# A change to a kernel

A Trainium2 kernel in raw Bass. Each change is traced through the code before it is run; then its result is given, and at the end why.

## The inputs

From the reference program:

~~~python
D_MODEL = 1024
BATCH = 1
SEQ = 256
DEPTH = 1
DEC_BATCH = 8
DEC_SEQ = 1
PAST_LEN = 2048
PAGE_SIZE = 128
N_META = 16
D_POOL = D_MODEL // 2
N_POOL_GROUPS = 4
POOL_GROUP = D_POOL // N_POOL_GROUPS
POOL_WINDOWS = (2, 4, 8, 16)
POOL_BUF = max(POOL_WINDOWS) - 1
D_CONV = D_MODEL // 2
CONV_WIDTH = 3
CONV_BUF = CONV_WIDTH - 1
D_IN_PROJ = D_POOL + 3 * D_CONV + 2 * D_MODEL
N_EXPERTS = 32
TOP_K = 4
D_FF = D_MODEL
SWIGLU_LIMIT = 7.0
SWIGLU_ALPHA = 1.702
MOE_BLOCK = 128
RMS_EPS = 1e-5
kernel_name = 'hybrid_pool_shortconv_moe_step'
_drawn_inputs = setup_inputs
def setup_inputs(seed: int = 0) -> dict:
    key = jax.random.key(seed)
    ks = jax.random.split(key, 24)
    n = jax.random.normal
    f32 = jnp.float32
    return {
        'x_prompt': n(ks[0], (BATCH, SEQ, D_MODEL), f32),
        'x_sample': n(ks[1], (DEC_BATCH, DEC_SEQ, D_MODEL), f32),
        'state_pool': n(ks[2], (DEPTH, DEC_BATCH, POOL_BUF, D_POOL), f32),
        'state_conv': n(ks[3], (DEPTH, DEC_BATCH, CONV_BUF, D_CONV), f32),
        'meta_tokens': n(ks[4], (N_META, D_MODEL), f32),
        'g_mix': 1.0 + 0.01 * n(ks[5], (DEPTH, D_MODEL), f32),
        'w_in': n(ks[6], (DEPTH, D_MODEL, D_IN_PROJ), f32) * D_MODEL ** -0.5,
        'w_pool_grp': n(ks[7], (DEPTH, N_POOL_GROUPS, POOL_GROUP, POOL_GROUP), f32) * POOL_GROUP ** -0.5,
        'pool_scale': 1.0 + 0.02 * n(ks[8], (DEPTH, D_POOL), f32),
        'w_pool_up': n(ks[9], (DEPTH, D_POOL, D_MODEL), f32) * D_POOL ** -0.5,
        'w_conv': n(ks[10], (DEPTH, CONV_WIDTH, D_CONV), f32) * CONV_WIDTH ** -0.5,
        'w_conv_out': n(ks[11], (DEPTH, D_CONV, D_MODEL), f32) * D_CONV ** -0.5,
        'w_o': n(ks[12], (DEPTH, D_MODEL, D_MODEL), f32) * D_MODEL ** -0.5,
        'g_ffn': 1.0 + 0.01 * n(ks[13], (DEPTH, D_MODEL), f32),
        'w_router': n(ks[14], (DEPTH, D_MODEL, N_EXPERTS), f32) * D_MODEL ** -0.5,
        'b_router': 0.01 * n(ks[15], (DEPTH, N_EXPERTS), f32),
        'w_gu': n(ks[16], (DEPTH, N_EXPERTS, D_MODEL, 2 * D_FF), f32) * D_MODEL ** -0.5,
        'b_gu': 0.01 * n(ks[17], (DEPTH, N_EXPERTS, 2 * D_FF), f32),
        'w_down': n(ks[18], (DEPTH, N_EXPERTS, D_FF, D_MODEL), f32) * D_FF ** -0.5,
        'b_down': 0.01 * n(ks[19], (DEPTH, N_EXPERTS, D_MODEL), f32),
        'g_final': 1.0 + 0.01 * n(ks[20], (D_MODEL,), f32),
    }
def setup_inputs(seed=0):
    import zlib
    import numpy as np
    out = dict(_drawn_inputs(seed))
    spreads = {}
    factors = {'b_gu': 8.0, 'b_down': 8.0, 'g_final': 5.868}
    for name, (base, spread) in spreads.items():
        noise = np.random.default_rng([zlib.crc32(name.encode()), seed]).standard_normal(out[name].shape)
        drawn = base * np.exp(spread * noise) if base else spread * noise
        out[name] = __import__('jax').numpy.asarray(drawn.astype(out[name].dtype))
    for name, factor in factors.items():
        out[name] = (out[name] * factor).astype(out[name].dtype)
    return out
~~~

## The kernel

This version passes the check below. Parts that the changes do not touch are left out, as marked.

~~~python
from contextlib import ExitStack
import concourse.bass as bass
from concourse import mybir
ALU = mybir.AluOpType
ACT = mybir.ActivationFunctionType
AXX = mybir.AxisListType.X
F32 = mybir.dt.float32
F32R = mybir.dt.float32r
BF16 = mybir.dt.bfloat16
I32 = mybir.dt.int32
U32 = mybir.dt.uint32
P = 128
D = 1024
KT = D // P
HALF = 512
CH = HALF // P
META, PROMPT, SAMPLE = 16, 256, 8
TOK = PROMPT + SAMPLE
COLS = META + TOK
NT = 3
WINDOWS = (2, 4, 8, 16)
PBUF, CBUF, CW = 15, 2, 3
E, TOPK = 32, 4
SLOTS = 64
ROUNDS = -(-TOK // SLOTS)
ITEMS = ROUNDS * E
LIMIT, ALPHA, EPS = 7.0, 1.702, 1e-5
PARTS_AT = (0, 32, 64)
ORDER = (2, 0, 1)
BD_AT = (32, 64, 96)
AHEAD = 6
WIN_SLOTS = 6
LAST_BANKS = (6, 0, 2)
# ... lines 34 to 40 stand in the diff
RANK_BANKS = (6, 4, 6)
COUNT_BANK = 7
TURN_BANKS = ((5, 6), (7, 0))
def build(nc, x_prompt, x_sample, state_pool, state_conv, meta_tokens, g_mix, w_in, w_pool_grp, pool_scale,
          w_pool_up, w_conv, w_conv_out, w_o, g_ffn, w_router, b_router, w_gu, b_gu, w_down, b_down, g_final,
          y_prompt, y_sample, new_pool_prompt, new_conv_prompt, new_pool_sample, new_conv_sample):
    with ExitStack() as ctx:
        def sb(name, shape, dt=F32):
            return ctx.enter_context(nc.sbuf_tensor(name, shape, dt))
        def sem(name):
            return ctx.enter_context(nc.semaphore(name))
        with nc.sbuf_tensor("win_low", [P, WIN_SLOTS, 2 * D], F32R) as win_low, \
                nc.sbuf_tensor("win_high", [P, 2, 2 * D], F32R) as win_high, \
                nc.sbuf_tensor("h_high", [P, KT, COLS], F32R) as h_high, \
                nc.sbuf_tensor("values", [P, 10880 - KT * COLS], F32), \
                nc.sbuf_tensor("cb_high", [P, CH, TOK], F32R) as cb_high, \
                nc.sbuf_tensor("pa_low", [P, CH, TOK], F32R) as pa_low, \
                nc.sbuf_tensor("cb_low", [P, CH, TOK], F32R) as cb_low, \
                nc.sbuf_tensor("between", [P, 14336 - 10880 - 3 * CH * TOK], F32), \
                nc.sbuf_tensor("pa_high", [P, CH, TOK], F32R) as pa_high, \
                nc.sbuf_tensor("end_of_ring", [P, 8 * 2 * D - 14336 - CH * TOK], F32), \
                nc.sbuf_tensor("h_low", [P, KT, COLS], F32R) as h_low, \
                nc.sbuf_tensor("rest_of_half", [P, CH * D - KT * COLS], F32), \
                nc.sbuf_tensor("pool_low", [P, CH, D], F32R) as pool_low:
            pass
        with nc.sbuf_tensor("first_slots", [P, 4, 2 * D], F32), \
                nc.sbuf_tensor("wo_high_1", [P, KT, HALF], F32R) as wo_high_1, \
                nc.sbuf_tensor("wo_low_1", [P, KT, HALF], F32R) as wo_low_1, \
                nc.sbuf_tensor("second_slots", [P, 7, 2 * D], F32), \
                nc.sbuf_tensor("m_low", [P, KT, PROMPT], F32R) as m_low, \
                nc.sbuf_tensor("wo_low_0", [P, KT, HALF], F32R) as wo_low_0, \
                nc.sbuf_tensor("wo_high_0", [P, KT, HALF], F32R) as wo_high_0:
# ... lines 73 to 76 left out
        with nc.sbuf_tensor("m_high", [P, 7, HALF], F32R) as m_high:
            pass
        XP = sb("XP", [P, 7, D], BF16)
# ... lines 80 to 97 left out
        with nc.sbuf_tensor("rest_high", [P, HALF], F32) as rest_high, \
                nc.sbuf_tensor("rest_low", [P, HALF], F32) as rest_low:
            pass
        y_high = sb("y_high", [P, HALF], F32R)
        y_low = sb("y_low", [P, HALF], F32R)
# ... lines 103 to 107 left out
        PS = ctx.enter_context(nc.psum_tensor("PS", [P, 8, HALF], F32))
        hgu = work[:, 0:1024]
        sig = work[:, 1024:1536]
        act_last = work[:, HALF:2 * HALF].rearrange("p (j h s) -> p j h s", j=CH, h=2)
# ... lines 112 to 141 left out
        samp_second = sb("samp_second", [SAMPLE, D], BF16)
# ... lines 143 to 148 left out
        rests = {(2, 0): rest_high[:], (2, 1): rest_low[:],
# ... lines 150 to 159 left out
        below_small = sb("below_small", [P, P], BF16)
# ... lines 161 to 180 left out
        pool_high = by_rows(win_low[:, 4:6, :])
        conv_out = by_rows(gu_ring[:, 0:2, :])
        conv_low = by_rows(win_low[:, 0:2, :])
        conv_high = by_rows(win_low[:, 2:4, :])
        win_landed = [sem(f"win_landed{s}") for s in range(WIN_SLOTS)]
        x_landed = [sem(f"x_landed{t}") for t in range(NT)]
        gmix_landed = sem("gmix_landed")
        rows_landed = sem("rows_landed")
        grp_landed = sem("grp_landed")
        up_landed = sem("up_landed")
        convout_landed = sem("convout_landed")
        wo_landed = [sem(f"wo_landed{h}") for h in range(2)]
        late_landed = sem("late_landed")
        consts = sem("consts")
        rows_turned = sem("rows_turned")
        rows_kept = sem("rows_kept")
        squared = sem("squared")
        rooted = sem("rooted")
        meaned = sem("meaned")
        normed = sem("normed")
        first_part = sem("first_part")
# ... lines 202 to 207 stand in the diff
        win_rounded = sem("win_rounded")
        win_ready = sem("win_ready")
        z_done = sem("z_done")
        z_kept = sem("z_kept")
        cv_done = sem("cv_done")
        dve = sem("dve")
        cb_ready = sem("cb_ready")
        pm_ready = sem("pm_ready")
        tails_turned = sem("tails_turned")
        tails_kept = sem("tails_kept")
        grp_done = sem("grp_done")
        pa_ready = sem("pa_ready")
        branches = sem("branches")
        up_rounded = sem("up_rounded")
        up_split = sem("up_split")
        pa_rounded = sem("pa_rounded")
        pa_split = sem("pa_split")
        cb_rounded = sem("cb_rounded")
        cb_split = sem("cb_split")
        convout_rounded = sem("convout_rounded")
        convout_split = sem("convout_split")
# ... lines 229 to 239 left out
        resid = sem("resid")
        x2_turned = sem("x2_turned")
        x2_kept = sem("x2_kept")
# ... lines 243 to 245 left out
        pick_early = sem("pick_early")
# ... lines 247 to 250 left out
        mask_ready = sem("mask_ready")
        ranks = sem("ranks")
# ... lines 253 to 303 left out
        def _(sp):
# ... lines 305 to 327 left out
            def load_wo(h):
                sp.dma_start(wo_half[h], w_o[0].rearrange("(k p) n -> p k n", p=P)[:, :, HALF * h:HALF * h + HALF]
# ... lines 330 to 339 left out
            def load_down(e, h, dynamic):
                rows = slice(HALF * h, HALF * h + HALF)
# ... lines 342 to 410 left out
            for q in range(CH):
                h, j = q // 2, 2 * (q % 2)
                sp.dma_start(down_last[:, 2 * q:2 * q + 2, :],
                             w_down[0, E - 1, HALF * h:HALF * h + HALF, :].rearrange("(p j) n -> p j n", j=CH
# ... lines 415 to 419 left out
                sp.wait_ge(fin, t + 1)
                sp.dma_start(y_prompt[0, t * P:(t + 1) * P, :], Y[:, t, :]).then_inc(stored, 16)
            sp.wait_ge(fin, 3)
            sp.dma_start(y_sample[:, 0, :], Y[0:SAMPLE, 2, :]).then_inc(stored, 16)
            sp.wait_ge(stored, 16 * 9)
        @block.gpsimd
        def _(pool):
            nc.gpsimd.memset(ident[:], 0.0).then_inc(consts, 1)
            nc.gpsimd.memset(below[:], 1.0).then_inc(consts, 1)
            nc.gpsimd.memset(table[:], -1.0).then_inc(consts, 1)
            nc.gpsimd.iota(scr_a.bitcast(I32)[:, 0:2 * SLOTS], pattern=[[0, 2], [1, SLOTS]], base=0,
                           channel_multiplier=0).then_inc(consts, 1)
            pool.wait_ge(consts, 4)
            nc.gpsimd.memset(table[:, :, NT:2 * NT], 0.0).then_inc(consts, 1)
            nc.gpsimd.affine_select(out=ident[:], in_=ident[:], compare_op=ALU.not_equal, fill=1.0, base=0,
                                    pattern=[[-1, P]], channel_multiplier=1).then_inc(consts, 1)
            nc.gpsimd.affine_select(out=below[:], in_=below[:], compare_op=ALU.is_gt, fill=0.0, base=0,
                                    pattern=[[1, P]], channel_multiplier=-1).then_inc(consts, 1)
            nc.gpsimd.tensor_copy(slot_no[:], scr_a.bitcast(I32)[:, 0:2 * SLOTS]).then_inc(consts, 1)
            for k in range(KT):
                pool.wait_ge(m_rounded, k + 1)
# ... lines 441 to 446 stand in the diff
            act.dma_start(Y[0:SAMPLE, 2, :], x_sample[:, 0, :]).then_inc(x_landed[2], 16)
            act.dma_start(Y[SAMPLE:SAMPLE + META, 2, :], meta_tokens).then_inc(x_landed[2], 16)
            nc.scalar.preload_act_table(ACT.Sqrt)
            def sum_squares(t, rows, squares):
                nc.scalar.activation(squares, Y[rows, t, :], ACT.Square,
                                     accum_out=stat[rows, 0, t:t + 1]).then_inc(squared, 1)
            act.wait_ge(dve, 3)
            for t in range(NT):
                rows = slice(0, P if t < 2 else SAMPLE + META)
                act.wait_ge(x_landed[t], 16 if t < 2 else 32)
                sum_squares(t, rows, XN1[rows, t, :])
                act.wait_ge(squared, t + 1)
                nc.scalar.activation(stat[rows, 2, t:t + 1], stat[rows, 0, t:t + 1], ACT.Sqrt, scale=1.0 / D,
                                     bias=eps[rows, :]).then_inc(rooted, 1)
            def by_chunk(block, half):
                return block.rearrange("p (k n) -> p k n", k=KT)[:, :, P * half:P * half + P]
            def round_half(half):
                act.wait_ge(win_landed[0], 16)
                nc.scalar.activation(by_chunk(win_high[:, 0, :], half), by_chunk(gu_ring[:, 0, :], half),
                                     ACT.Copy).then_inc(win_rounded, 1)
            def round_block(b):
# ... lines 468 to 480 left out
            def keep_z(n):
                if n < 12:
                    dst, cols = ((uT, COLS), (cT, COLS), (bT, TOK))[n // 4]
                    act.wait_ge(z_done, n + 1)
                    nc.scalar.activation(dst[:, n % 4, :], PS[:, n % 4, 0:cols], ACT.Copy).then_inc(z_kept, 1)
# ... lines 486 to 558 left out
            def root(n, t, squares):
                rows = slice(0, P if t < 2 else SAMPLE)
# ... lines 561 to 563 left out
            def half_squares(n, t, h):
                rows = slice(0, P if t < 2 else SAMPLE)
                if h:
                    act.wait_ge(meaned, 1 + ORDER.index(t))
                nc.scalar.activation(junk[rows, 0:HALF], Y[rows, t, HALF * h:HALF * h + HALF], ACT.Square,
                                     accum_out=stat[rows, 0, t:t + 1]).then_inc(squared, 1)
                if h:
                    act.wait_ge(squared, NT + n + 1)
                    nc.scalar.activation(stat[rows, 2, t:t + 1], stat[rows, 0, t:t + 1], ACT.Sqrt, scale=1.0 / D,
                                         bias=stat[rows, 1, t:t + 1]).then_inc(rooted, 1)
            def part(n, t, h):
                rows = slice(0, P if t < 2 else SAMPLE)
                cols = slice(HALF * h, HALF * h + HALF)
                dst = XP[:, t, cols] if t < 2 else XP[0:SAMPLE, 6, cols]
                nc.scalar.activation(dst, Y[rows, t, cols], ACT.Copy, scale=stat[rows, 3, t:t + 1]
                                     ).then_inc(first_part, 1)
            def next_part(n, t, h):
                rows = slice(0, P if t < 2 else SAMPLE)
                cols = slice(HALF * h, HALF * h + HALF)
                dst = XP[:, 2 + t, cols] if t < 2 else XP[PARTS_AT[1]:PARTS_AT[1] + SAMPLE, 6, cols]
                nc.scalar.activation(dst, rests[(t, h)][rows, :], ACT.Copy).then_inc(second_part, 1)
            def keep_turned(n, t, h):
                act.wait_ge(x2_turned, n + 1)
                if t < 2:
                    nc.scalar.activation(x2T[:, CH * h:CH * h + CH, P * t:P * t + P],
                                         PS[:, TURN_BANKS[t][h], :].rearrange("p (k t) -> p k t", k=CH),
                                         ACT.Copy).then_inc(x2_kept, 1)
                else:
                    nc.scalar.activation(x2T[:, :, 2 * P:TOK],
                                         PS[:, 4, 0:KT * SAMPLE].rearrange("p (k t) -> p k t", k=KT),
                                         ACT.Copy).then_inc(x2_kept, 1)
            act.wait_ge(resid, 1)
            for h in range(2):
                half_squares(h, 2, h)
            keep_turned(0, 2, None)
            act.wait_ge(resid, 2)
            half_squares(2, 0, 0)
            act.wait_ge(resid, 3)
            half_squares(3, 1, 0)
# ... lines 603 to 619 stand in the diff
            act.wait_ge(resid, 5)
            half_squares(5, 1, 1)
            act.wait_ge(normed, 6)
            for h in range(2):
                part(4 + h, 1, h)
            for h in range(2):
                act.wait_ge(first_rest, 5 + h)
                next_part(4 + h, 1, h)
            act.wait_ge(shifted, 1)
            nc.scalar.activation(ex, ex, ACT.Exp).then_inc(exped, 1)
            def back(i, way=spread, gate=slot_gate, bank=4):
                act.wait_ge(spread_turned, i + 1)
                nc.scalar.activation(way[:].rearrange("p t s -> p (t s)"), PS[:, bank, 0:NT * P],
                                     ACT.Copy).then_inc(spread_ready, 1)
                nc.scalar.activation(gate[:], PS[:, bank, NT * P:NT * P + 1], ACT.Copy).then_inc(spread_ready, 1)
            def high(i, gate=slot_gate, bank=4):
                act.wait_ge(down_used, 4 * i + 4)
                act.wait_ge(spread_ready, 2 * i + 2)
                nc.scalar.activation(y_high[:], PS[:, bank, :], ACT.Copy, scale=gate[:]).then_inc(high_ready, 1)
            def sigmoid(i):
                act.wait_ge(g_ready, i + 1)
                nc.scalar.activation(sig, hgu[:, 0:HALF], ACT.Sigmoid, scale=ALPHA).then_inc(sig_ready, 1)
            def keep_gate(i, first, before=0):
# ... lines 643 to 647 left out
                nc.scalar.activation(hgu[:, 0:HALF], PS[:, 0, :], ACT.Copy).then_inc(gate_kept, 1)
# ... lines 649 to 656 left out
            for t in range(NT):
                cols = P if t < 2 else SAMPLE
                nc.scalar.activation(GT[t][:, 0:cols], PS[0:E, 4, P * t:P * t + cols], ACT.Copy).then_inc(gt_kept, 1)
# ... lines 660 to 676 left out
        def _(pe):
# ... lines 678 to 683 left out
            for t in range(NT):
                pe.wait_ge(normed, 1 + t)
# ... lines 686 to 693 left out
            def turn_small_rows():
# ... lines 695 to 701 left out
                for c in range(16):
                    cols = bgu_rows[:, HALF * (c // CH):HALF * (c // CH) + HALF].rearrange("e (p j) -> e j p", j=CH)
                    last = nc.tensor.transpose(PS[:, 5, E * c:E * c + E], cols[:, c % CH, :], ident[0:E, 0:E])
# ... lines 705 to 713 left out
            for n in range(NCHUNK):
# ... lines 715 to 720 left out
                w_high, w_low = (part.rearrange("p (k n) -> p k n", k=KT)
                                 for part in (win_high[:, b % 2, :], win_low[:, b % WIN_SLOTS, :]))
                parts = ((w_high, h_high), (w_high, h_low), (w_low, h_high))
                def product(k, part, first, final):
                    w, h = parts[part]
                    return mm(PS[:, n % 4, 0:COLS - lo], w[:, k, P * (n % 2):P * (n % 2) + P], h[:, k, lo:COLS],
                              start=first, stop=final)
                if n < 2:
                    for part in range(3):
                        pe.wait_ge(*((win_rounded, n + 1), (h_ready, 6), (win_ready, n + 1))[part])
                        if part == 0:
                            pe.wait_ge(h_rounded, 6)
                        for k in range(KT):
                            last = product(k, part, k == 0 and part == 0, k == KT - 1 and part == 2)
                else:
                    pe.wait_ge(win_ready, b + 2)
                    for k in range(KT):
                        for part in range(3):
                            last = product(k, part, k == 0 and part == 0, k == KT - 1 and part == 2)
# ... lines 740 to 758 left out
            def branch(n, m, weights, values):
                parts = tuple(zip(weights, values))
                for k in range(CH):
                    for part, (w, x) in enumerate(parts):
                        last = mm(PS[:, 4 + n % 4, 0:TOK], w[:, k, P * m:P * m + P], x[:, k, :],
                                  start=(k == 0 and part == 0), stop=(k == CH - 1 and part == 2))
# ... lines 765 to 819 left out
            def count(at, lhsT, t, start, stop):
                return mm(PS[:, RANK_BANKS[at] if at < NT else COUNT_BANK, E * at:E * at + E], lhsT, mask_small[:, t, :], start=start, stop=stop)
            def fill(n):
                for _ in range(n):
                    mm(PS[:, 3, :], ones[:], XP[:, 0, 0:HALF], start=True, stop=True)
# ... lines 825 to 833 left out
                              stop=(k == KT - 1))
            last.then_inc(wo_done, 1)
            out_highs(1, 0)
            out_highs(0, 1)
            pe.wait_ge(resid, 1)
            turn_samples()
            out_lows(0, 0)
            out_lows(1, 0)
            pe.wait_ge(wr_ready, 1)
            pe.wait_ge(x2_kept, 1)
            route_rows(2)
            out_lows(0, 1)
            out_highs(1, 1, range(0, 2))
            pe.wait_ge(resid, 2)
            turn_rows(0, 0)
            out_highs(1, 1, range(2, 4))
            pe.wait_ge(resid, 3)
            turn_rows(1, 0)
            out_highs(1, 1, range(4, 6))
            pe.wait_ge(resid, 4)
            turn_rows(0, 1)
# ... lines 855 to 864 stand in the diff
            pe.wait_ge(resid, 5)
            turn_rows(1, 1)
            pe.wait_ge(mask_ready, 2)
            count(0, ones[:], 2, True, False)
# ... lines 869 to 875 stand in the diff
                m, q = divmod(k, 2)
                for n, (part, t) in enumerate(parts):
                    last = mm(PS[:, 5, SLOTS * k:SLOTS * k + SLOTS],
# ... lines 879 to 889 stand in the diff
                last = count(3, ones[:], t, n == 0, n == NT - 1)
            last.then_inc(counted, 1)
            pe.wait_ge(pick_ready, 1)
            for k in range(KT):
                last = mm(PS[:, 5, SLOTS * k:SLOTS * k + SLOTS], by_row(P, 1, k), pick_first[:], start=False,
                          stop=(k == KT - 1))
            last.then_inc(gathered, 1)
            fill(2)
            def turn_gates():
                pe.wait_ge(mask_ready, 4)
                for t in range(NT):
                    rows = P if t < 2 else SAMPLE
                    last = nc.tensor.transpose(PS[0:E, 4, P * t:P * t + rows], G[0:rows, t, :], ident[0:rows, 0:rows])
                last.then_inc(gt_turned, 1)
            def gather():
                for k in range(KT):
                    last = gather_parts(k, ((0, 0), (2, 0), (4, 0), (1, 1), (3, 1), (5, 1), (6, 2)), True, True)
                last.then_inc(gathered, 1)
            def scatter(t, way=spread, bank=6, bias=False):
                halves = [(h, slice(SLOTS * h, SLOTS * h + SLOTS)) for h in range(2)]
                if bias:
                    for h, _ in halves:
                        mm(PS[:, bank + h, :], GT[t], bdown_rows[t][:, HALF * h:HALF * h + HALF],
# ... lines 913 to 923 left out
            def gate_up(i, u, landed, two_before, bias=None):
                pe.wait_ge(xg_ready, i + 1)
                for k in range(KT):
# ... lines 927 to 929 left out
                    for b in range(2):
                        for h in range(2):
                            last = mm(PS[SLOTS * h:SLOTS * h + SLOTS, b, :], XgT[:, k, :],
                                      w[:, D * b + HALF * h:D * b + HALF * h + HALF],
# ... lines 934 to 945 left out
            def down(i, weights=down_ring, landed=None, bank=4, before=None, acts=actT[:]):
                pe.wait_ge(spread_ready, 2 * i + 2)
                pe.wait_ge(act_ready, i + 1)
                for f in range(KT):
# ... lines 950 to 953 left out
                    for h in range(2):
                        last = mm(PS[SLOTS * h:SLOTS * h + SLOTS, bank, :], acts[:, f % 4, f // 4, :],
                                  weights[:, f, HALF * h:HALF * h + HALF], start=(f == 0), stop=(f == KT - 1))
# ... lines 957 to 960 left out
                            pe.wait_ge(low_ready, before + 1)
                        scatter(f // 2, spread, LAST_BANKS[f // 2])
            def turn(i):
                pe.wait_ge(gate_kept, i + 1)
                by_j = hgu.rearrange("s (b p j) -> s b j p", b=2, j=CH)
                for j in range(CH):
                    last = nc.tensor.transpose(PS[:, 2, P * j:P * j + P], by_j[:, 0, j, :], ident[:])
                last.then_inc(gate_turned, 1)
                pe.wait_ge(up_kept, i + 1)
                for j in range(CH):
                    last = nc.tensor.transpose(PS[:, 3, P * j:P * j + P], by_j[:, 1, j, :], ident[:])
                last.then_inc(up_turned, 1)
            def item(i, u, landed, before=None, two_before=None, bias=None):
                gate_up(i, u, landed, two_before, bias)
                if before is not None:
                    way_back(before)
                pe.wait_ge(pick_ready, i + 2)
                gather()
                if before is not None:
                    down(before)
                turn(i)
# ... lines 982 to 988 stand in the diff
            pe.wait_ge(more_ready, 1)
            more = pe.value_load(more_sb[0:1, 0:1], min_val=0, max_val=ROUNDS - 1)
            with pe.Fori(0, more * (E // 2) + (E // 2 - 3)) as pair:
                item(2 * pair + 2, 0, 16 * pair + 48, 2 * pair + 1, 2 * pair)
                item(2 * pair + 3, 1, 16 * pair + 48, 2 * pair + 2, 2 * pair + 1)
            def from_end(n):
                return more * E + (E - n)
            last, before, two_before = from_end(1), from_end(2), from_end(3)
            landed = more * (8 * E) + (8 * E + 16)
            pe.wait_ge(gt_kept, NT + 1)
            pe.wait_ge(late_landed, 80)
            item(from_end(4), 0, more * (8 * E) + 8 * E, from_end(5), from_end(6), bias=0)
            item(two_before, 1, more * (8 * E) + 8 * E, from_end(4), from_end(5), bias=1)
            item(before, 0, landed, two_before, from_end(4), bias=2)
            gate_up(last, 1, landed, two_before)
            way_back(before)
            turn(last)
            down(before)
            way_back(last, 5)
            pe.wait_ge(added, more * (3 * E) + (3 * (E - 3) + 4))
# ... lines 1009 to 1014 left out
        def _(v):
            tt, ts, stt = nc.vector.tensor_tensor, nc.vector.tensor_scalar, nc.vector.scalar_tensor_tensor
            count = [0]
            def step(ins):
                count[0] += 1
                ins.then_inc(dve, 1)
                v.wait_ge(dve, count[0])
            def mark(ins):
                count[0] += 1
                ins.then_inc(dve, 1)
            def done():
                v.wait_ge(dve, count[0])
# ... lines 1027 to 1029 left out
            mark(nc.vector.memset(XP[:, 6, :], 0.0))
# ... lines 1031 to 1041 left out
            def rstd(n, tiles):
                ts(stat[:, 1, tiles], stat[:, 0, tiles], 1.0 / D, EPS, ALU.mult, ALU.add).then_inc(meaned, 1)
                v.wait_ge(rooted, n + 1)
                step(nc.vector.reciprocal(stat[:, 3, tiles], stat[:, 2, tiles]))
            done()
            for t in range(NT):
                rows = slice(0, P if t < 2 else SAMPLE + META)
                v.wait_ge(rooted, t + 1)
                step(nc.vector.reciprocal(stat[rows, 3, t:t + 1], stat[rows, 2, t:t + 1]))
                if t == 0:
                    v.wait_ge(gmix_landed, 16)
                stt(XN1[rows, t, :], Y[rows, t, :], stat[rows, 3, t:t + 1], g_mix_all[rows, :], ALU.mult,
                    ALU.mult).then_inc(normed, 1)
            def by_chunk(block, half):
                return block.rearrange("p (k n) -> p k n", k=KT)[:, :, P * half:P * half + P]
            def low_half(half):
                v.wait_ge(win_rounded, half + 1)
                tt(by_chunk(win_low[:, 0, :], half), by_chunk(gu_ring[:, 0, :], half),
                   by_chunk(win_high[:, 0, :], half).bitcast(F32), ALU.subtract).then_inc(win_ready, 1)
            def low_block(b):
                v.wait_ge(win_rounded, b + 2)
                tt(win_low[:, b % WIN_SLOTS, :], gu_ring[:, b % WIN_SLOTS, :],
                   win_high[:, b % 2, :].bitcast(F32), ALU.subtract).then_inc(win_ready, 1)
            for n, (turned, high, rest) in enumerate(zip(turned_pieces(), h_pieces(h_high), h_pieces(h_low))):
                v.wait_ge(h_rounded, n + 1 if n < 4 else 6)
                tt(rest, turned, high.bitcast(F32), ALU.subtract).then_inc(h_ready, 1)
# ... lines 1068 to 1070 left out
            def up_rest(half):
                v.wait_ge(up_rounded, half + 1)
                rows = slice(2 * half, 2 * half + 2)
                tt(pool_low[:, rows, :], pool_up[:, rows, :], pool_high[:, rows, :].bitcast(F32), ALU.subtract
                   ).then_inc(up_split, 1)
            def convout_rest(half):
                v.wait_ge(convout_rounded, half + 1)
                rows = slice(2 * half, 2 * half + 2)
                tt(conv_low[:, rows, :], conv_out[:, rows, :], conv_high[:, rows, :].bitcast(F32), ALU.subtract
                   ).then_inc(convout_split, 1)
            end = META + PROMPT
            def pooling(g, w):
                src, span, bufs = uT[:, g, :], 1, [scr_a, scr_b]
                while span < w:
                    dst = bufs[0]
                    lo = 2 * span - 1
                    step(tt(dst[:, lo:end], src[:, lo:end], src[:, lo - span:end - span], ALU.add))
                    src, span, bufs = dst, 2 * span, bufs[::-1]
                step(stt(pmT[:, g, 0:PROMPT], src[:, META:end], 1.0 / w, uT[:, g, META:end], ALU.mult,
                         ALU.subtract))
                step(nc.vector.tensor_reduce(scr_a[:, 0:SAMPLE], poolT[:, g, :, PBUF + 1 - w:PBUF], AXX, ALU.add))
                step(tt(scr_a[:, 0:SAMPLE], scr_a[:, 0:SAMPLE], uT[:, g, end:COLS], ALU.add))
                stt(pmT[:, g, PROMPT:TOK], scr_a[:, 0:SAMPLE], 1.0 / w, uT[:, g, end:COLS], ALU.mult,
                    ALU.subtract).then_inc(pm_ready, 1)
                v.wait_ge(pm_ready, g + 1)
            def gated_value(c):
                v.wait_ge(z_done, 13 + c)
                tt(cvT[:, c, :], PS[:, c, 0:COLS], cT[:, c, :], ALU.mult).then_inc(cv_done, 1)
            def convolution(c):
# ... lines 1100 to 1104 left out
                step(ts(accs, convT[:, c, :, 0], tap[0], None, ALU.mult))
                mark(stt(acc, cv[:, META - 1:end - 1], tap[1], acc, ALU.mult, ALU.add))
                step(stt(accs, convT[:, c, :, 1], tap[1], accs, ALU.mult, ALU.add))
                mark(stt(acc, cv[:, META:end], tap[2], acc, ALU.mult, ALU.add))
                step(stt(accs, cv[:, end:COLS], tap[2], accs, ALU.mult, ALU.add))
                tt(cbT[:, c, :], scr_a[:, 0:TOK], bT[:, c, :], ALU.mult).then_inc(cb_ready, 1)
                v.wait_ge(cb_ready, c + 1)
            for b in range(NCHUNK // 2):
# ... lines 1113 to 1132 left out
                if b == 13:
                    v.wait_ge(pa_rounded, 1)
                    tt(pa_low[:], paT, pa_high[:].bitcast(F32), ALU.subtract).then_inc(pa_split, 1)
                    up_rest(1)
                    v.wait_ge(cb_rounded, 1)
                    tt(cb_low[:], cbT, cb_high[:].bitcast(F32), ALU.subtract).then_inc(cb_split, 1)
            v.wait_ge(z_kept, 28)
            for m in range(KT):
                v.wait_ge(pooled, m + 1)
                tt(gatesT[:, m, :], PS[:, 4 + m % 4, 0:TOK], gatesT[:, m, :], ALU.mult).then_inc(gated, 1)
                if m in (1, 3):
                    convout_rest(m // 2)
            for m in range(KT):
                v.wait_ge(branches, m + 1)
                v.wait_ge(gated, m + 1)
                step(tt(scr_a[:, 0:TOK], PS[:, 4 + m % 4, 0:TOK], gatesT[:, KT + m, :], ALU.mult))
                tt(mT[:, m, :], gatesT[:, m, 0:PROMPT], scr_a[:, 0:PROMPT], ALU.add).then_inc(summed, 1)
                tt(mT_samp[:, m, :], gatesT[:, m, PROMPT:TOK], scr_a[:, PROMPT:TOK], ALU.add).then_inc(mixed, 1)
                v.wait_ge(mixed, m + 1)
            mark(nc.vector.memset(ones[:], 1.0))
            mark(nc.vector.tensor_copy(below_small[:], below[:]))
# ... lines 1154 to 1162 left out
            tt(wr[:], wr[:], g_ffn_cols.unsqueeze(2).to_broadcast([P, KT, E]), ALU.mult).then_inc(wr_ready, 1)
            done()
            def wo_rest(h, j):
                v.wait_ge(wo_done, 1)
                v.wait_ge(wo_rounded, 2 * h + j + 1)
                ks = slice(4 * j, 4 * j + 4)
                tt(wo_low[h][:, ks, :], wo_half[h][:, ks, :], wo_high[h][:, ks, :].bitcast(F32), ALU.subtract
                   ).then_inc(wo_split, 1)
            def residual(t, h):
                if t < 2:
                    v.wait_ge(wo_done, 2 * h + t + 2)
                    cols = slice(HALF * h, HALF * h + HALF)
                    tt(Y[:, t, cols], PS[:, 2 * t + h, :], Y[:, t, cols], ALU.add).then_inc(resid, 1)
                else:
                    v.wait_ge(samp_staged, 4)
                    tt(Y[0:SAMPLE, 2, :], samp_stage, Y[0:SAMPLE, 2, :], ALU.add).then_inc(resid, 1)
            def half_mean(n, t):
                rows = slice(0, P if t < 2 else SAMPLE)
                v.wait_ge(squared, NT + (1, 3, 4)[n])
                ts(stat[rows, 1, t:t + 1], stat[rows, 0, t:t + 1], 1.0 / D, EPS, ALU.mult, ALU.add).then_inc(meaned, 1)
            def norm(n, t):
                rows = slice(0, P if t < 2 else SAMPLE)
                v.wait_ge(rooted, 4 + n)
                nc.vector.reciprocal(stat[rows, 3, t:t + 1], stat[rows, 2, t:t + 1]).then_inc(normed, 1)
                v.wait_ge(normed, 4 + n)
            def keep_rest(n, t, h):
                rows = slice(0, P if t < 2 else SAMPLE)
                cols = slice(HALF * h, HALF * h + HALF)
                src = XP[:, t, cols] if t < 2 else XP[0:SAMPLE, 6, cols]
                v.wait_ge(first_part, n + 1)
# ... lines 1193 to 1208 stand in the diff
                step(stt(logits[rows, t, 0:E], PS[rows, LOGIT_BANKS[t], E * t:E * t + E], stat[rows, 3, t:t + 1], br_all[rows, :],
                         ALU.mult, ALU.add))
                step(nc.vector.max(sought[rows, t, :], logits[rows, t, 0:E]))
                step(nc.vector.memset(sought[rows, t, TOPK:8], MARK))
                step(nc.vector.match_replace(others[rows, t, :], sought[rows, t, :], logits[rows, t, :], GONE))
                tt(mask_small[rows, t, :], others[rows, t, 0:E], logits[rows, t, 0:E], ALU.not_equal
                   ).then_inc(mask_ready, 1)
            def place(t):
                rows = slice(0, P if t < 2 else SAMPLE)
                step(stt(pos1[rows, t, :], PS[rows, RANK_BANKS[t], E * t:E * t + E], 1.0, mask_small[rows, t, :], ALU.add, ALU.mult))
                step(ts(table[rows, 0:E, t], pos1[rows, t, :], -1.0, None, ALU.add))
                if t == 2:
                    for at in PARTS_AT[1:]:
                        mark(nc.vector.tensor_copy(table[at:at + SAMPLE, 0:E, NT - 1], table[0:SAMPLE, 0:E, NT - 1]))
                    done()
            def first_pick(t, n):
                v.wait_ge(ranks, n)
                if t == 2:
                    place(2)
                    return tt(pick[:, 2, :], slot_no[:, 0:SLOTS], table[:, 0, 2:3].to_broadcast([P, SLOTS]), ALU.is_equal)
                return stt(pick[:, t, :], slot_no[:, 0:SLOTS], PS[:, RANK_BANKS[t], E * t:E * t + 1],
                           mask_small[:, t, 0:1].to_broadcast([P, SLOTS]), ALU.is_equal, ALU.mult)
            wo_rest(0, 0)
            wo_rest(0, 1)
            residual(2, None)
            half_mean(0, 2)
            wo_rest(1, 0)
            wo_rest(1, 1)
            norm(0, 2)
            residual(0, 0)
            half_mean(1, 0)
            residual(1, 0)
            half_mean(2, 1)
            top_mask(0, 2)
            residual(0, 1)
# ... lines 1244 to 1264 stand in the diff
            tt(first_scale[:], mask_small[:, 1, 0:1], stat[:, 3, 1:2], ALU.mult).then_inc(scale_ready, 1)
            v.wait_ge(scale_ready, 1)
            v.wait_ge(ranks, 3)
            stt(pick_first[:], slot_no[:, 0:SLOTS], PS[:, RANK_BANKS[1], E:E + 1],
                first_scale[:].to_broadcast([P, SLOTS]), ALU.is_equal, ALU.mult).then_inc(pick_ready, 1)
            def keep_gathered(count):
                v.wait_ge(gathered, count)
                tt(XgT[:], PS[:, 5, :].rearrange("p (k s) -> p k s", k=KT),
                   g_ffn_cols.unsqueeze(2).to_broadcast([P, KT, SLOTS]), ALU.mult).then_inc(xg_ready, 1)
            tt(ex, logits[:, :, 0:E], sought[:, :, 0:1].to_broadcast([P, NT, E]), ALU.subtract).then_inc(shifted, 1)
            keep_rest(4, 1, 0)
            keep_rest(5, 1, 1)
            keep_gathered(1)
            place(0)
            place(1)
            def fill_slots(r):
                step(ts(table[:, E * r:E * r + E, 0:NT].rearrange("p e t -> p t e"), pos1, -1.0 - SLOTS * r, None,
                        ALU.add))
                for at in PARTS_AT[1:]:
                    mark(nc.vector.tensor_copy(table[at:at + SAMPLE, E * r:E * r + E, NT - 1],
                                               table[0:SAMPLE, E * r:E * r + E, NT - 1]))
                done()
            def make_pick(i):
# ... lines 1288 to 1292 left out
                tt(pick[:], slot_no[:, 0:SLOTS].unsqueeze(1).to_broadcast([P, NT, SLOTS]),
                   cur[:].unsqueeze(2).to_broadcast([P, NT, SLOTS]), ALU.is_equal).then_inc(pick_ready, 1)
            def make_twice(i):
# ... lines 1296 to 1299 left out
                tt(pick_twice[:], slot_no[:].unsqueeze(1).to_broadcast([P, NT, 2 * SLOTS]),
# ... lines 1301 to 1303 left out
            for h in range(2):
                keep_third(4 + h, 1, h)
            v.wait_ge(exped, 1)
            step(tt(ex, ex, mask_small[:], ALU.mult))
            step(nc.vector.tensor_reduce(exs, ex, AXX, ALU.add))
            step(ts(exs, exs, 0.5, None, ALU.max))
            step(nc.vector.reciprocal(exs, exs))
            tt(G, ex, exs.unsqueeze(2).to_broadcast([P, NT, E]), ALU.mult).then_inc(mask_ready, 1)
            v.wait_ge(mask_ready, 4)
            for r in range(ROUNDS):
                if r:
                    fill_slots(r)
                for t in range(NT):
                    rows = slice(0, P if t < 2 else SAMPLE)
# ... lines 1318 to 1320 left out
            step(nc.vector.tensor_reduce(most, PS[:, COUNT_BANK, NT * E:NT * E + E], AXX, ALU.max))
            step(tt(over, bounds, most.to_broadcast([P, ROUNDS - 1]), ALU.is_lt))
            step(nc.vector.tensor_reduce(most, over, AXX, ALU.add))
# ... lines 1324 to 1327 left out
            def add_rows(i, t, bank=6):
                rows = slice(0, P if t < 2 else SAMPLE)
                v.wait_ge(scattered, 3 * i + (t + 1))
                tt(Y[rows, t, :].rearrange("p (h n) -> p h n", h=2), PS[rows, bank:bank + 2, :],
                   Y[rows, t, :].rearrange("p (h n) -> p h n", h=2), ALU.add).then_inc(added, 1)
            gate, up = hgu[:, 0:HALF], hgu[:, HALF:2 * HALF]
            def biased(b, e):
                bias = bias_gu[:, e, b, :, :].rearrange("p j h -> p (j h)") if type(e) is int else \
                    bias_gu[:, bass.ds(e, 1), b, :, :].rearrange("p a j h -> p (a j h)")
                tt(hgu[:, HALF * b:HALF * b + HALF].rearrange("p (c s) -> p c s", s=SLOTS),
                   PS[:, 2 + b, :].rearrange("p (c s) -> p c s", s=SLOTS),
                   bias.unsqueeze(2).to_broadcast([P, 8, SLOTS]), ALU.add).then_inc((g_biased, u_biased)[b], 1)
            def swiglu(i, e, acts=actT[:]):
# ... lines 1341 to 1353 left out
                tt(acts.rearrange("p j h s -> p (j h s)"), up, sig, ALU.mult).then_inc(act_ready, 1)
            def low_part(i, gate=slot_gate, bank=4):
                v.wait_ge(high_ready, i + 1)
                stt(y_low[:], PS[:, bank, :], gate[:], y_high[:].bitcast(F32), ALU.mult,
                    ALU.subtract).then_inc(low_ready, 1)
# ... lines 1359 to 1394 left out
            for t in range(NT):
                rows = slice(0, P if t < 2 else SAMPLE)
                v.wait_ge(squared, 3 * NT + t + 1)
                rstd(6 + t, slice(t, t + 1))
# ... lines 1399 to 1403 left out
_OUTS = [((1, PROMPT, D), 'float32'), ((SAMPLE, 1, D), 'float32'), ((1, 1, PBUF, HALF), 'float32'),
         ((1, 1, CBUF, HALF), 'float32'), ((1, SAMPLE, PBUF, HALF), 'float32'), ((1, SAMPLE, CBUF, HALF), 'float32')]
# ... lines 1406 to 1422 left out
~~~

## The check

Each version is built for the chip and then run in the instruction-level simulator with its race detector on. The run must end, and the outputs must be finite and agree with the reference within bounds. A version can fail by a data race, a semaphore race, a deadlock, NaN or inf, wrong values, a read of memory that it has not written, or a refusal by the build. The simulator fills memory that was never written with NaN and refuses most reads of bytes that still belong to an earlier tile.

## Change 1, to the kernel above

~~~diff
--- before.py
+++ after.py
@@ -34,7 +34,7 @@
 NCHUNK = 32
 WARM = (16, 2, 2, 6)
 EW = E + 8 - TOPK
-FILL = (4, 6)
+FILL = 2
 MARK = -1e38
 GONE = -3e38
 LOGIT_BANKS = (1, 2, 4)
@@ -202,6 +202,8 @@
         first_rest = sem("first_rest")
         second_part = sem("second_part")
         third_part = sem("third_part")
+        samp_moved = sem("samp_moved")
+        samp_third = sem("samp_third")
         x_turned = sem("x_turned")
         h_rounded = sem("h_rounded")
         h_ready = sem("h_ready")
@@ -441,6 +443,16 @@
                 nc.gpsimd.tensor_tensor(out=m_low[:, k, :].rearrange("p (t n) -> p t n", t=2),
                                         in0=mT[:, k, :].rearrange("p (t n) -> p t n", t=2),
                                         in1=m_high_of(k).bitcast(F32), op=ALU.subtract).then_inc(m_split, 1)
+            for h in range(2):
+                cols = slice(HALF * h, HALF * h + HALF)
+                pool.wait_ge(second_part, h + 1)
+                nc.gpsimd.tensor_copy(samp_second[:, cols], XP[PARTS_AT[1]:PARTS_AT[1] + SAMPLE, 6, cols]
+                                      ).then_inc(samp_moved, 1)
+                pool.wait_ge(samp_moved, h + 1)
+                pool.wait_ge(first_rest, h + 1)
+                nc.gpsimd.tensor_tensor(out=XP[PARTS_AT[2]:PARTS_AT[2] + SAMPLE, 6, cols],
+                                        in0=rests[(2, h)][0:SAMPLE, :], in1=samp_second[:, cols], op=ALU.subtract
+                                        ).then_inc(samp_third, 1)
         @block.scalar
         def _(act):
             act.dma_start(Y[:, 1, :], x_prompt[0, P:2 * P, :]).then_inc(x_landed[1], 16)
@@ -603,17 +615,17 @@
             act.wait_ge(normed, 4)
             for h in range(2):
                 part(h, 2, h)
+            act.wait_ge(resid, 4)
+            half_squares(4, 0, 1)
             keep_turned(1, 0, 0)
             keep_turned(2, 1, 0)
+            act.wait_ge(normed, 5)
+            part(2, 0, 0)
+            part(3, 0, 1)
+            keep_turned(3, 0, 1)
             for h in range(2):
                 act.wait_ge(first_rest, h + 1)
                 next_part(h, 2, h)
-            act.wait_ge(resid, 4)
-            half_squares(4, 0, 1)
-            keep_turned(3, 0, 1)
-            act.wait_ge(normed, 5)
-            part(2, 0, 0)
-            part(3, 0, 1)
             for h in range(2):
                 act.wait_ge(first_rest, 3 + h)
                 next_part(2 + h, 0, h)
@@ -855,10 +867,10 @@
             pe.wait_ge(x2_kept, 2)
             route_rows(0, range(0, 4))
             out_highs(1, 1, range(6, 8)).then_inc(wo_high_read, 1)
+            pe.wait_ge(mask_ready, 1)
+            count(2, below_small[:], 2, True, True).then_inc(ranks, 1)
             out_lows(1, 1, range(0, 4))
             pe.wait_ge(x2_kept, 4)
-            pe.wait_ge(mask_ready, 1)
-            count(2, below_small[:], 2, True, True).then_inc(ranks, 1)
             route_rows(0, range(4, 8))
             out_lows(1, 1, range(4, 8))
             route_rows(1, range(0, 4))
@@ -869,7 +881,7 @@
             count(0, below_small[:], 0, False, True).then_inc(ranks, 1)
             count(1, ones[:], 2, True, False)
             count(1, ones[:], 0, False, False)
-            fill(FILL[0])
+            fill(FILL)
             pe.wait_ge(x2_last_kept, 1)
             route_rows(1, range(4, 8))
             def gather_parts(k, parts, first, final):
@@ -879,11 +891,11 @@
                               XP[:, part, 2 * P * m:2 * P * m + 2 * P].rearrange("t (p r) -> t r p", r=2)[:, q, :],
                               pick[:, t, :], start=(first and n == 0), stop=(final and n == len(parts) - 1))
                 return last
-            pe.wait_ge(third_part, 4)
+            pe.wait_ge(samp_third, 2)
+            pe.wait_ge(third_part, 2)
             pe.wait_ge(pick_early, 2)
             for k in range(KT):
                 gather_parts(k, ((0, 0), (2, 0), (4, 0), (6, 2)), k == 0, False)
-            fill(FILL[1])
             pe.wait_ge(mask_ready, 3)
             count(1, below_small[:], 1, False, True).then_inc(ranks, 1)
             for n, t in enumerate(ORDER):
@@ -982,7 +994,7 @@
             gate_up(0, 0, 32, None)
             turn_gates()
             pe.wait_ge(pick_ready, 2)
-            pe.wait_ge(third_part, 6)
+            pe.wait_ge(third_part, 4)
             gather()
             turn(0)
             item(1, 1, 32, 0)
@@ -1193,16 +1205,10 @@
                 stt(rests[(t, h)][rows, :], Y[rows, t, cols], stat[rows, 3, t:t + 1], src, ALU.mult, ALU.subtract
                     ).then_inc(first_rest, 1)
             def keep_third(n, t, h):
-                rows = slice(0, P if t < 2 else SAMPLE)
                 cols = slice(HALF * h, HALF * h + HALF)
                 v.wait_ge(second_part, n + 1)
                 v.wait_ge(first_rest, n + 1)
-                if t < 2:
-                    tt(XP[:, 4 + t, cols], rests[(t, h)], XP[:, 2 + t, cols], ALU.subtract).then_inc(third_part, 1)
-                else:
-                    step(nc.vector.tensor_copy(samp_second[:, cols], XP[PARTS_AT[1]:PARTS_AT[1] + SAMPLE, 6, cols]))
-                    tt(XP[PARTS_AT[2]:PARTS_AT[2] + SAMPLE, 6, cols], rests[(t, h)][rows, :], samp_second[:, cols],
-                       ALU.subtract).then_inc(third_part, 1)
+                tt(XP[:, 4 + t, cols], rests[(t, h)], XP[:, 2 + t, cols], ALU.subtract).then_inc(third_part, 1)
             def top_mask(n, t):
                 rows = slice(0, P if t < 2 else SAMPLE)
                 v.wait_ge(logits_done, n + 1)
@@ -1244,21 +1250,19 @@
             for h in range(2):
                 keep_rest(h, 2, h)
             norm(1, 0)
+            keep_rest(2, 0, 0)
+            keep_rest(3, 0, 1)
             v.wait_ge(mask_ready, 1)
             first_pick(2, 1).then_inc(pick_early, 1)
-            keep_rest(2, 0, 0)
-            keep_rest(3, 0, 1)
             top_mask(1, 0)
             residual(1, 1)
-            for h in range(2):
-                keep_third(h, 2, h)
+            keep_third(2, 0, 0)
             v.wait_ge(x2_turned, 5)
             nc.vector.tensor_copy(x2T[:, CH:KT, P:2 * P], PS[:, TURN_BANKS[1][1], :].rearrange("p (k t) -> p k t", k=CH)
                                   ).then_inc(x2_last_kept, 1)
             v.wait_ge(mask_ready, 2)
             first_pick(0, 2).then_inc(pick_early, 1)
-            for h in range(2):
-                keep_third(2 + h, 0, h)
+            keep_third(3, 0, 1)
             norm(2, 1)
             top_mask(2, 1)
             v.wait_ge(mask_ready, 3)
~~~

### Trace

1. The diff, hunk by hunk.
   - `FILL` becomes 2.
   - Semaphores `samp_moved` and `samp_third` appear.
   - GpSimd gains a two-trip loop over `samp_second`, `XP[32:40, 6]`, `XP[64:72, 6]` and `rests[(2, h)]`.
   - ScalarE reorders `half_squares(4, 0, 1)`, `keep_turned`, `part` and `next_part`.
   - TensorE moves `count(2, ...)` (bank 6, columns 64:96) above `out_lows(1, 1, range(0, 4))` and above the `x2_kept` 4 wait.
   - `fill(FILL)` replaces `fill(FILL[0])`, and `fill(FILL[1])` goes.
   - The wait on `third_part` 4 becomes `samp_third` 2 plus `third_part` 2. The later wait of 6 becomes 4.
   - `keep_third` loses its sample branch.
   - VectorE reorders `keep_rest`, `first_pick` and `keep_third`.

2. `FILL`: the printed uses are `fill(FILL[0])` and `fill(FILL[1])`. One becomes `fill(FILL)`, two matmuls into bank 3, and the other is removed. No index on an integer remains in the printed lines.

3. GpSimd loop, h = 0. `second_part` 1 comes from `next_part(0, 2, 0)`, which writes `XP[32:40, 6, 0:512]`. The copy puts it in `samp_second[0:8, 0:512]` and raises `samp_moved` to 1, and that wait covers the read on other Q7 cores that the Trainium skill's GPSIMD Engine Reference warns about. `first_rest` 1 covers `rest_high[0:8]`. The subtraction then writes `XP[64:72, 6, 0:512]`. With h = 1 the counts are 2, 2 and 2. All operands are SBUF, with start partitions 0, 32 and 64. Bytes are written before every read.

4. Do later writers of those bytes outrun GpSimd? The scope of `rest_high` closes right before `y_high`, which may take the same bytes. `y_high` is written in `high(i)` after `down_used`, and TensorE reaches `down` only after `samp_third` 2. The zeroing of `XP[:, 6, :]` is far earlier, in the startup code. The remaining entries of `rests` are in left-out lines, so reuse of `rests[(2, h)]` by another tile cannot be judged. Nothing printed shows a fault.

5. `third_part`: the increments are now `keep_third(2)`, `(3)`, `(4)`, `(5)`, reaching 1 to 4. The wait of 2 covers row tile 0, and the wait of 4 covers row tile 1. The sample part is covered by `samp_third` 2. All the counts match.

6. ScalarE order against deadlock. After `part(0)` and `part(1)` it waits `resid` 4. VectorE reaches that with `residual(0, 1)`, after `residual(1, 0)`, `half_mean(2, 1)` and `top_mask(0, 2)`. `half_mean(2, 1)` needs `squared` 3 + 4 = 7, which `half_squares(3, 1, 0)` supplied earlier. `top_mask(0, 2)` needs `logits_done` 1, from `route_rows(2)`, which of `x2_kept` needs only 1. `residual(0, 1)` needs `wo_done` 4, from matmuls ahead of any `x2_kept` 2 wait. The new ScalarE wait closes no cycle.

7. `half_squares(4, 0, 1)` waits `meaned` 1 + 1 = 2 from `half_mean(1, 0)`, raises `squared` to 8, then waits 3 + 4 + 1 = 8. `rooted` becomes 5, and `norm(1, 0)` waits 5 and makes `normed` 5. Then `part(2)` and `part(3)` take `first_part` to 4, matching `keep_rest(2)` and `keep_rest(3)`. `next_part` 0 to 3 still raise `second_part` in order. The ScalarE sequence counts correctly.

8. TensorE around the moved count. The order is: `pe.wait_ge(resid, 4)`, `turn_rows(0, 1)`, `pe.wait_ge(x2_kept, 2)`, `route_rows(0, range(0, 4))`, `out_highs(1, 1, range(6, 8))`, `pe.wait_ge(mask_ready, 1)`, `count(2, below_small[:], 2, True, True)`, `out_lows(1, 1, range(0, 4))`, `pe.wait_ge(x2_kept, 4)`.
   The count writes `PS[:, RANK_BANKS[2], 64:96]`, and `RANK_BANKS = (6, 4, 6)`, so it is bank 6.

9. Who still uses bank 6? `TURN_BANKS = ((5, 6), (7, 0))`, so the turn for t = 0, h = 1 uses bank 6. The body of `turn_rows` is left out, but its consumer is printed: `keep_turned(3, 0, 1)` waits `x2_turned` 4 and copies `PS[:, TURN_BANKS[0][1], :]`, all 512 columns of bank 6, into `x2T[:, 4:8, 0:128]`. The turns run samples, (0, 0), (1, 0), (0, 1), so `x2_turned` 4 is exactly the turn before the moved count.

10. Does some other wait make the count follow that copy? `x2_kept` rises 1 for samples, 2 for `keep_turned(1)`, 3 for `keep_turned(2)` and 4 for `keep_turned(3)`. Ahead of the count TensorE has waited only for 2. `mask_ready` 1 comes from `top_mask(0, 2)`, which VectorE finishes before it even does `residual(0, 1)`, so it precedes `resid` 4 and says nothing about the copy. `resid` 4 precedes the turn itself. The wait that did order it, `x2_kept` 4, now comes after the count.

11. Reverse direction: does ScalarE wait for the count? `keep_turned(3)` follows `resid` 4, `x2_turned` 3, `normed` 5 and `x2_turned` 4. None derives from `ranks`: `norm(1, 0)` precedes `first_pick(2, 1)` on VectorE. So the matmul write and the ScalarE read of bank 6, columns 64:96 included, are ordered by nothing in either direction.

12. Timing also favours the clash. After `keep_turned(1)` allows TensorE on, ScalarE still has `keep_turned(2)`, the `normed` 5 wait and two 512-column parts before it reads bank 6. TensorE has four routing chunks and two output chunks. If the count lands first, one part of `x2T` for row tile 0 holds rank counts and its logits are wrong. If the two overlap, the Trainium skill's PSUM page says a TensorE write with a ScalarE read in one bank and quadrant is a `PSUM_COLLISION`.

13. Remaining VectorE moves. `first_pick(2, 1)` waits `ranks` 1 from the count, which depends on nothing later on VectorE. `keep_third(2, 0, 0)` waits `second_part` 3, whose ScalarE path needs `first_rest` 3 from the `keep_rest(2, 0, 0)` now placed above it. `keep_third(3, 0, 1)` waits 4 likewise. `x2_last_kept` follows `x2_turned` 5, which TensorE reaches after the first `first_pick` inputs. No cycle appears.

14. Weighing. The new GpSimd path and the recounted semaphores hold on the printed lines, and no deadlock shows. The moved count writes bank 6 while the transposed half of row tile 0 may still be unread. The missing ordering exists on every schedule, whereas wrong logits depend on who arrives first, and the race detector is expected to report before any comparison. The forecast is a data race between TensorE's count and ScalarE's `keep_turned(3, 0, 1)` on bank 6.

Verdict before the run: it fails with a data race (chance of passing: 4 in 100).

### Result

The version failed with a data race.

~~~text
PsumBankConflict: PSUM bank conflict (core 0): PE WRITE(PS) and the earlier Activation READ(PS) both use PSUM bank 6, partitions 0-31, and nothing orders them: the earlier instruction is Activation instruction #111 and engine PE is only synchronized with Activation instructions through #107.
Prior Instruction I-796 : ACT Activation wait:S[x2_turned]>=4 out=[dt.float32@work_set+1056:[[2112, 128], [264, 4], [1, 128]]] in=[dt.float32@PS_set+3072:[[4096, 128], [1, 512]], 0, 1, 0] func=ActivationFunctionType.Copy  update:S[x2_kept]++1
Current Instruction I-2387 :  PE Matmult wait:S[mask_ready]>=1 out=[dt.float32@PS_set+3136:[[4096, 128], [1, 32]]] in=[dt.bfloat16@mask_small_set+64:[[96, 128], [1, 32]], dt.bfloat16@below_small_set:[[128, 128], [1, 128]]] start_tensor_calc=True stop_tensor_calc=True tile_size=(128, 128) tile_position=(0, 0)  update:S[ranks]++1
~~~

## Trying a fix

Step 10 found this fault: Activation #111 is `keep_turned(3, 0, 1)`, reading bank 6 and raising `x2_kept`; PE's `count(2, ...)` was synchronized only through Activation #107. The wait for `x2_kept` 4 must precede the count; raising it keeps the count above `out_lows(1, 1, range(0, 4))`.

~~~diff
--- before.py
+++ after.py
@@ -868,8 +868,8 @@
             route_rows(0, range(0, 4))
             out_highs(1, 1, range(6, 8)).then_inc(wo_high_read, 1)
+            pe.wait_ge(x2_kept, 4)
             pe.wait_ge(mask_ready, 1)
             count(2, below_small[:], 2, True, True).then_inc(ranks, 1)
             out_lows(1, 1, range(0, 4))
-            pe.wait_ge(x2_kept, 4)
             route_rows(0, range(4, 8))
             out_lows(1, 1, range(4, 8))
~~~

`x2_kept` 4 is raised by the very read of bank 6 that raced, so the count now follows it. That read needs `normed` 5 and `x2_turned` 4, neither of which depends on the count or on `out_lows`, so no cycle forms and no count changes. The remaining risk is a second fault that the first one hid, above all in the new GpSimd path or in left-out uses of its bytes. A pass is likely. Chance of passing: 88 in 100.

The patched version passed the check.

The run confirms that the order now suffices in the simulator; the patched version was not run on a chip. The patch cures the fault, but `out_lows(1, 1, range(0, 4))` can no longer overlap the bank 6 copy. Restoring the count's old place, after that call, would keep that overlap. The forecast's "or on `out_lows`" holds only for the two `out_lows(1, 1, ...)` calls that follow the count: `x2_turned` 4 comes after `out_lows(0, 1)` in TensorE's order. That `turn_rows(0, 1)` is what raises `x2_turned` to 4 rests on its left-out body; the count in the message and the run that ended agree with it.

## Why change 1 failed

The deciding rule is in the Trainium skill's PSUM page: two engines that use one bank and quadrant must be ordered, whatever the columns. In the first kernel the wait for `x2_kept` 4 stood before the count and supplied that order. By that page an actual overlap on a chip raises `PSUM_COLLISION` and can return wrong read data. Neither that nor an early count was run on a chip.

The trace in hindsight. The forecast was right. Steps 8 to 11 decided it, and they hold. Step 3 gives one wrong reason: Q7 cores are counted from an operand's start partition, so the 8-partition copy and subtraction run on the same core, and the `samp_moved` wait orders a write and a read of that one core, not a read on other cores. Its conclusion that the wait orders the two still holds. Step 6 rests on left-out lines, since the increments of `wo_done` and `logits_done` are not all printed, and step 9 on the left-out body of `turn_rows`. Step 4 left reuse of `rests[(2, h)]` open. The patched version keeps the new GpSimd path, the recounted `third_part` waits and the ScalarE order, so under the simulator those doubts close; that pass settles nothing about the chip.

To carry over. When a matmul is moved above a semaphore wait, list every read and write by another engine of the PSUM bank and quadrants that it writes, whatever the columns. Check that each one is still ordered before or after the matmul. If the matmul is given another bank instead, make the same check for that bank.
